# Transformer block with forget-gated attention, gated convolution and gated feed-forward

A Trainium2 kernel in Tile, and a series of changes to it. Each change is traced through the code, then its result is given.

The kernel normalises the input in tiles of 128 rows, transposes them on the tensor engine and forms most of its projections as Strassen-style products over split high and low halves. Results of the projection jobs go to DRAM tiles such as `qk_dram`, `ya_dram` and `sg_dram` and are loaded again later. Attention runs as 24 steps, in which scores, exponentials, transposed probabilities `ptT` and `pv_pair` products overlap, while `filler` slips in quarters of the `branch_a` groups. Output projection and feed-forward follow, with `um` reused as a large buffer. The framework orders reads, writes and slot reuse through the tiles, while `strict` and `pinned` carry engine names for fixed order and `ahead` raises scheduling priority.

## The inputs

The reference program's inputs, by name, type and shape:

~~~text
x: float32 [1, 1024, 1024]
norm_mix_pre: float32 [1, 1024]
norm_mix_post: float32 [1, 1024]
w_in: float32 [1, 1024, 5128]
b_f: float32 [1, 8]
conv_w: float32 [1, 3, 512]
w_branch: float32 [1, 2, 512, 1024]
w_out: float32 [1, 1024, 1024]
norm_ffn_pre: float32 [1, 1024]
norm_ffn_post: float32 [1, 1024]
w_gate_up: float32 [1, 1024, 5632]
w_down: float32 [1, 2816, 1024]
~~~

## The kernel

This version passes the check below. Parts that the changes do not touch are left out, as marked.

~~~python
from collections import defaultdict, deque
from contextlib import ExitStack
from types import SimpleNamespace
import concourse.bass as bass
import concourse.tile as tile
from concourse import mybir
from concourse.masks import make_identity, make_upper_triangular
from concourse._compat import with_exitstack
F32 = mybir.dt.float32
F32R = mybir.dt.float32r
AF = mybir.ActivationFunctionType
ALU = mybir.AluOpType
PSUM = bass.MemoryType.PSUM
DRAM = bass.MemoryType.DRAM
P = 128
S = 1024
D = 1024
KT = D // P
ST = S // P
NC = 512
H = 8
HD = 64
AW = 512
FH = 2816
NF = FH // P
NK = NF // 2
NG = (NK + 1) // 2
EPS = 1e-6
BIG = 1e30
C_Q, C_K, C_V = 0, 512, 1024
C_GB, C_GC, C_HC = 1544, 2056, 2568
C_GATE_C, C_GATE_A = 3080, 4104
VF = AW + H
HV = VF // 2
TAIL = 4
NPRE = 11
# ... lines 37 to 54 left out
):
# ... lines 56 to 59 left out
        def __init__(self, name):
            self.name, self.engine = name, getattr(bass_nc, name)
# ... lines 62 to 78 left out
    def pool(name, bufs=1, side="left", space=None):
        kw = dict(name=name, bufs=bufs)
        if space is not DRAM:
            kw["reuse_waits"] = "tile"
        if space is not None:
            kw["space"] = space
        else:
            kw["side"] = side
        stack = ExitStack()
        ctx.callback(stack.close)
        return stack.enter_context(tc.tile_pool(**kw)), stack.close
    def f32(ap):
        return ap.bitcast(F32)
    def add(o, a, b):
        nc.vector.tensor_tensor(o, a, b, op=ALU.add)
    def sub(o, a, b):
        nc.vector.tensor_tensor(o, a, b, op=ALU.subtract)
    def mul(o, a, b):
        nc.vector.tensor_tensor(o, a, b, op=ALU.mult)
    def pinned(call, *names):
        was, strict[0] = strict[0], names
        call()
        strict[0] = was
    def ahead(call, by=80):
        with tc.high_priority(offset=by):
            call()
    def copy(o, a):
        nc.scalar.activation(o, a, AF.Copy)
    def split(hi, lo, src):
        copy(hi, src)
        sub(lo, src, f32(hi))
# ... lines 110 to 117 left out
    stat.tile([P, 56], F32, name="pad", bufs=1)
    dpool, _ = pool("dram", space=DRAM)
    c_dram = dpool.tile([H, S], F32, name="c_dram")
    v_dram = dpool.tile([S, AW], F32, name="v_dram")
    x2_dram = dpool.tile([S, D], F32, name="x2_dram")
    qk_dram = [dpool.tile([2, P, S], F32, name=f"qk_dram{j}") for j in range(4)]
    ya_dram = [dpool.tile([P, S], F32, name=f"ya_dram{m}") for m in range(4)]
    a_dram = {
        o: [dpool.tile([2, P, NC], F32, name=f"a_dram{o}{g}") for g in range(NG)]
        for o in ("A11", "A12", "A22", "S1", "S2", "S3", "S4")
    }
    pre_dram = [dpool.tile([2, P, NC], F32, name=f"pre_dram{f}") for f in range(NPRE)]
    ri_dram = [dpool.tile([2, S], F32, name=f"ri_dram{j}") for j in range(4)]
    wo_dram = dpool.tile([4, 4, P, 2, NC], F32, name="wo_dram")
    sg_dram = [dpool.tile([2, P, S], F32, name=f"sg_dram{d}") for d in range(8)]
    cw = cpool.tile([P, 4, 4], F32, name="cw")[:, :3, :]
    bf = cpool.tile([P, 2 * H], F32, name="bf")[:, :H]
    ff = cpool.tile([P, ST, H], F32, name="ff")
    ident = cpool.tile([P, P], F32, name="ident")
    make_identity(bass_nc, ident)
    tri = cpool.tile([P, P], F32, name="tri")
    make_upper_triangular(bass_nc, tri)
    ones = cpool.tile([P, P], F32, name="ones")
    nc.vector.memset(ones, 1.0)
    mask = cpool.tile([P, P], F32, name="mask")
    def bcast_row(row, p, **kw):
        g = p.tile([P, row.shape[-1]], F32, **kw)
        nc.sync.dma_start(g, row.partition_broadcast(P))
        return g
    def st_tile(name, w=1):
        return stat.tile([P, w], F32, tag=name, name=name)
    def rms_scale(ssq, rest=None, tile_=st_tile, w=1):
        return rms_finish(*rms_root(ssq, rest, tile_, w), tile_, w)
    def rms_root(ssq, rest=None, tile_=st_tile, w=1):
        va, sq = (tile_(n, w) for n in ("va", "sq"))
        eps = EPS if rest is None else rest
        nc.vector.tensor_scalar(va, ssq, 1.0 / D, eps, op0=ALU.mult, op1=ALU.add)
        if rest is None:
            nc.scalar.activation(sq, va, AF.Sqrt)
        else:
            nc.scalar.activation(sq, ssq, AF.Sqrt, scale=1.0 / D, bias=rest)
        return va, sq
    def rms_finish(va, sq, tile_=st_tile, w=1):
        r0 = tile_("r0", w)
        nc.vector.reciprocal(r0, sq)
        t0, r1 = (tile_(n, w) for n in ("t0", "r1"))
        if w == 1:
            nc.vector.scalar_tensor_tensor(t0, r0, va, r0, op0=ALU.mult, op1=ALU.mult)
        else:
            mul(t0, r0, va)
            mul(t0, t0, r0)
        nc.vector.tensor_scalar(t0, t0, -0.5, 1.5, op0=ALU.mult, op1=ALU.add)
        mul(r1, r0, t0)
        return r1
    zp, z_close = pool("z", side="right")
    def z_tile(name, dt=F32, w=S):
        return zp.tile([P, S], dt, tag="z", name=name, bufs=2)[:, :w]
    h_pool, h_close = pool("h1", side="right")
    def h_pair(name, shape):
        return [h_pool.tile(shape, F32R, name=f"{name}{t}") for t in "hl"]
    hB11 = h_pair("hB11", [P, 4, NC])
    hT12 = h_pair("hT12", [P, 2, 4, NC])
    hB21 = h_pair("hB21", [P, 4, NC])
    hT34 = h_pair("hT34", [P, 2, 4, NC])
# ... lines 182 to 184 left out
    ap.tile([P, 32], F32, name="pad")
# ... lines 186 to 188 left out
    def load_x(st):
        xt = ax.tile([P, D], F32, tag="x", name="xt", bufs=3)
        nc.sync.dma_start(xt, x2d[st * P : (st + 1) * P, :])
        return xt
    wrs = []
    def vf_tile(tag="vf", dt=F32):
        return ap.tile([P, VF + 8], dt, tag=tag, name=tag, bufs=6)[:, :VF]
    def wv_tile():
        k = len(wrs)
        wrs.append(
            ax.tile([P, VF], F32, tag="wr", name="wr", bufs=4) if k < 4 else vf_tile()
        )
    def load_wv(k):
        nc.sync.dma_start(wrs[k], win[k * P : (k + 1) * P, C_V : C_V + VF])
    strict[0] = engines
    ap.tile([P, D], F32, tag="hn", name="room", bufs=2)
# ... lines 205 to 207 left out
    gm = ax.tile([P, D], F32, name="gm")
# ... lines 209 to 221 left out
    wvh, wvl = (
        av.tile([P, KT, 2, HV + 12], F32R, name=n)[:, :, :, :HV] for n in ("wvh", "wvl")
    )
    spin = psa.tile([P, 4, P], F32, tag="mm", name="spin")
    for _ in range(33):
        nc.tensor.transpose(spin[:, 0, :], ident, ident)
    def split_wv(k, halves="hl"):
        wr = wrs[k].rearrange("p (n c) -> p n c", n=2)
        if "h" in halves:
            copy(wvh[:, k], wr)
        if "l" in halves:
            sub(wvl[:, k], wr, f32(wvh[:, k]))
    def norm_sum(st):
        xt = xq.popleft()
        hn = ap.tile([P, D], F32, tag="hn", name="hn", bufs=2)
        ssq = st_tile("ssq")
        nc.scalar.activation(hn, xt, AF.Square, accum_out=ssq)
        return xt, hn, ssq
    def norm_rest(st, xt, hn, rs):
        for c in (n1, n2) if st < 2 else (slice(0, D),):
            nc.vector.scalar_tensor_tensor(
                hn[:, c], xt[:, c], rs, gm[:, c], op0=ALU.mult, op1=ALU.mult
            )
        if st + 3 < ST:
            xq.append(load_x(st + 3))
        return hn
    def norm(st):
        xt, hn, ssq = norm_sum(st)
        return norm_rest(st, xt, hn, rms_scale(ssq))
    hraw = ah.tile([P, KT, NC], F32, name="hraw")
    def turned(hn, q):
        tp = psa.tile([P, 4, P], F32, tag="mm", name="tp")
        for k in range(4):
            kt = 4 * q + k
            nc.tensor.transpose(tp[:, k, :], hn[:, kt * P : (kt + 1) * P], ident)
        return tp
    def upper(st, tps):
        ss = slice(st * P, (st + 1) * P)
        ops = [tuple(t[:, :, ss] for t in b) for b in (hB11, hB21)]
        def rest():
            for q in range(2):
                copy(hraw[:, 4 * q : 4 * q + 4, ss], tps[q])
        return ops, rest
    def turn(st, hn):
        sl = st % 4
        ss = slice(sl * P, (sl + 1) * P)
        tps = [turned(hn, q) for q in range(2)]
        if st < 4:
            ops, rest = upper(st, tps)
            for op, tp in zip(ops, tps):
                split(*op, tp)
            return ops, rest
        b12, b12h, b12l = (
            vf_tile(dt=dt)[:, :NC].rearrange("p (a b) -> p a b", b=P) for dt in (F32, F32R, F32R)
        )
        split(b12h, b12l, tps[0])
        bot = [t[:, :, ss] for t in hB22]
        split(*bot, tps[1])
        copy(b12, tps[0])
        def rest():
            t12, t34 = (
                z_tile(n).rearrange("p (t k s) -> p t k s", t=2, k=4) for n in ("t12", "t34")
            )
            sub(t12[:, 0], b12, hraw[:, 0:4, ss])
            sub(t12[:, 1], tps[1], t12[:, 0])
            sub(t34[:, 0], tps[1], b12)
            sub(t34[:, 1], hraw[:, 4:8, ss], t12[:, 1])
            split(*(t[:, :, :, ss] for t in hT12), t12)
            split(*(t[:, :, :, ss] for t in hT34), t34)
        return [(b12h, b12l), bot], rest
    def w0_tiles():
        return [
            w0.tile([P, KT, P], dt, tag=n, name=n, bufs=1)
            for n, dt in (("r0", F32), ("h0", F32R), ("l0", F32R))
        ]
    PASSES = dict(hh=(0, wvh), lh=(1, wvh), hl=(0, wvl))
    def v_bank():
        return psa.tile([P, 2, NC], F32, tag="pv", name="pv", bufs=2)
    def v_mm(pv, ops, k, which, start=False, stop=False):
        half, w = PASSES[which]
        for n in range(2):
            nc.tensor.matmul(
                pv[:, n, :HV], ops[k // 4][half][:, k % 4, :], w[:, k, n, :],
                start=start, stop=stop,
            )
    def v_out(st, pv):
        vs = av.tile([P, VF + 8], F32, tag="vs", name="vs", bufs=2)[:, :VF]
        copy(vs.rearrange("p (n c) -> p n c", n=2), pv[:, :, :HV])
        nc.gpsimd.dma_start(v_dram[st * P : (st + 1) * P, :], vs[:, :AW])
        return lambda: add(ff[:, st, :], vs[:, AW:VF], bf)
    def v_tile(st, ops, first=None):
        pv = v_bank()
        for k in range(KT):
            src = ops[k // 4]
            for n in range(2):
                mm3(
                    pv[:, n, :HV],
                    (src[0][:, k % 4, :], src[1][:, k % 4, :]),
                    (wvh[:, k, n, :], wvl[:, k, n, :]),
                    k == 0,
                    k == KT - 1,
                )
        if first is not None:
            first()
        v_out(st, pv)()
    def high(op, tp):
        copy(op[0], tp)
    def low(op, tp):
        sub(op[1], tp, f32(op[0]))
    one = norm_sum(0)
    rs0 = rms_scale(one[2])
    split_wv(0, "h")
    hn0 = norm_rest(0, *one[:2], rs0)
    split_wv(0, "l")
    tp0 = [turned(hn0, q) for q in range(2)]
    op0, rest0 = upper(0, tp0)
    high(op0[0], tp0[0])
    low(op0[0], tp0[0])
    split_wv(1, "h")
    split_wv(1, "l")
    one = norm_sum(1)
    split_wv(2, "h")
    root = rms_root(one[2])
    split_wv(3, "h")
    high(op0[1], tp0[1])
    for k in range(4, KT):
        split_wv(k, "h")
    rs1 = rms_finish(*root)
    hn1 = norm_rest(1, *one[:2], rs1)
    pv0 = v_bank()
    def v0(k, which, **kw):
        v_mm(pv0, op0, k, which, **kw)
    split_wv(2, "l")
    low(op0[1], tp0[1])
    for k in range(2):
        v0(k, "hh", start=k == 0)
    v0(0, "hl")
    for k in range(2):
        v0(k, "lh")
    v0(1, "hl")
    for k in (2, 3):
        v0(k, "hh")
        v0(k, "lh")
    v0(4, "hh")
    tp1 = [turned(hn1, q) for q in range(2)]
    v0(2, "hl")
    v0(4, "lh")
    for k in (5, 6, 7):
        for which in ("hh", "lh"):
            v0(k, which)
    op1, rest1 = upper(1, tp1)
    for k in (3, 4):
        split_wv(k, "l")
        v0(k, "hl")
    high(op1[0], tp1[0])
    low(op1[0], tp1[0])
    high(op1[1], tp1[1])
    split_wv(5, "l")
    low(op1[1], tp1[1])
    for k in (6, 7):
        split_wv(k, "l")
    pv1 = v_bank()
    def v1(k, which, **kw):
        v_mm(pv1, op1, k, which, **kw)
    for which in ("hh", "lh", "hl"):
        for k in range(4):
            v1(k, which, start=which == "hh" and k == 0)
    v0(5, "hl")
    for which in ("hh", "lh"):
        for k in range(4, KT):
            v1(k, which)
    rest0()
    hn = norm(2)
    three = norm_sum(3)
    cur = turn(2, hn)
    for k in (6, 7):
        v0(k, "hl", stop=k == 7)
    ff0 = v_out(0, pv0)
    rest1()
    for k in range(4, KT):
        v1(k, "hl", stop=k == 7)
    hn = norm_rest(3, *three[:2], rms_scale(three[2]))
    ff1 = v_out(1, pv1)
    strict[0] = ("vector", "scalar")
    for st in range(2, ST):
        ops, rest = cur
        if st + 1 < ST:
            cur = turn(st + 1, hn)
        if st + 2 < ST:
            hn = norm(st + 2)
        if st == 2:
            ff0()
            ff1()
            sub(mask, tri, ident)
            nc.vector.tensor_scalar(mask, mask, BIG, None, op0=ALU.mult)
        if st == 3:
            pinned(
                lambda: nc.sync.dma_start(cw, conv_w[0].rearrange("t (c p) -> p t c", p=P)),
                "sync",
            )
        if st + 3 == ST:
            ax_close()
            w0, w0_close = pool("w0", side="right")
            r0, h0, l0 = w0_tiles()
            nc.sync.dma_start(r0, win[:, C_Q : C_Q + P].rearrange("(k p) m -> p k m", p=P))
            split(h0, l0, r0)
        if st + 1 == ST:
            strict[0] = ("vector", "scalar")
        v_tile(st, ops, rest if st + 1 == ST else None)
        if st + 1 < ST:
            rest()
        if st > 2:
            strict[0] = ()
    ah_close()
    av_close()
# ... lines 437 to 439 left out
    def flat(t):
        return t.rearrange("p a b -> p (a b)")
    def kblk(t):
        return t.rearrange("p (a b) -> p a b", b=P)
    def wtile(tag, bufs, dt=F32, shape=(P, KT, P)):
        return wpool.tile(list(shape), dt, tag=tag, name=tag, bufs=bufs)
    def raw_t():
        return wtile("raw", 3)
    def hi_t():
        return wtile("hi", 4, F32R)
    def lo_t():
        return wtile("lo", 3, F32R)
    def s4_t():
        return wtile("s4", 1, F32, (P, 4, P))
    def s4h_t():
        return wtile("s4h", 2, F32R, (P, 4, P))
    def s4l_t():
        return wtile("s4l", 2, F32R, (P, 4, P))
    def kmaj(src):
        return src.rearrange("(k p) m -> p k m", p=P)
    LO, UP = slice(0, 4), slice(4, 8)
    def prep_first(src1, there=None):
        if there is None:
            r1 = raw_t()
            nc.sync.dma_start(r1, kmaj(src1))
            h1, l1 = hi_t(), lo_t()
            split(h1, l1, r1)
        else:
            r1, h1, l1 = there
        return dict(A11=(h1[:, LO], l1[:, LO]), A12=(h1[:, UP], l1[:, UP])), r1
    def prep_rest(src2, r1, behind=False):
        r2 = raw_t()
        nc.sync.dma_start(r2, kmaj(src2))
# ... lines 473 to 492 left out
    def prep_pair(src1, src2):
        w, r1 = prep_first(src1)
        return {**w, **prep_rest(src2, r1)}
    def prep_rest_alone(src1, src2):
        r1 = raw_t()
        nc.sync.dma_start(r1, kmaj(src1))
        return prep_rest(src2, r1, True)
    def bank(psp, name):
        return psp.tile([P, NC], F32, tag="mm", name=name)
    def prod(ps, w, b, first):
        (ah, al), (bh, bl) = w, b
        kw = {} if first else dict(skip_group_check=True)
        for k in range(4):
            mm3(
                ps,
                (ah[:, k, :], al[:, k, :]),
                (bh[:, k, :], bl[:, k, :]),
                first and k == 0,
                k == 3,
                **kw,
            )
    def t_(tmp, name):
        return tmp.tile([P, NC], F32, tag=name, name=name)
    def strassen_firsts(ws, hb, psp, tmp):
# ... lines 517 to 523 left out
        return list(zip(b1s, p1s))
    def strassen(w, hb, psp, tmp, p1=None, mid=None):
        b1 = None
        if p1 is None:
# ... lines 528 to 555 left out
        def more(self):
            if self.srcs and len(self.q) < 2:
                self.q.append(self.prep(*self.srcs.popleft()))
# ... lines 559 to 566 left out
    def wcols(c0):
        return win[:, c0 : c0 + P]
# ... lines 569 to 575 left out
    def forget_sums():
        tmp = s4_t().rearrange("p a b -> p (a b)").rearrange("p (n s h) -> n p s h", n=8, s=ST)
        names = ["na", "ea", "u1", "ln", "d1", "ru", "logf", "pre"]
        def ft(name):
            return tmp[names.index(name)]
        na = ft("na")
        nc.vector.scalar_tensor_tensor(na, ff, -1.0, ff, op0=ALU.mult, op1=ALU.min)
        ea = ft("ea")
        nc.scalar.activation(ea, na, AF.Exp)
        u1 = ft("u1")
        nc.vector.tensor_scalar(u1, ea, 1.0, None, op0=ALU.add)
        ln = ft("ln")
        nc.scalar.activation(ln, u1, AF.Ln)
        d1 = ft("d1")
        nc.vector.tensor_scalar(d1, u1, -1.0, None, op0=ALU.add)
        sub(d1, ea, d1)
        ru = ft("ru")
        nc.vector.reciprocal(ru, u1)
        mul(d1, d1, ru)
        add(ln, ln, d1)
        logf = ft("logf")
        nc.vector.scalar_tensor_tensor(logf, ff, 0.0, ln, op0=ALU.min, op1=ALU.subtract)
        pre = ft("pre")
        nc.gpsimd.memset(pre[:, 0, :], 0.0)
        for st in range(1, ST):
            add(pre[:, st, :], pre[:, st - 1, :], logf[:, st - 1, :])
        return logf, pre
    def forget_store(logf, pre):
        cps = bank(psm, "cps")[:, : ST * H].rearrange("p (s h) -> p s h", s=ST)
        nc.tensor.matmul(cps, tri, logf, start=True, stop=False)
        nc.tensor.matmul(cps, ones, pre, start=False, stop=True)
        cs_ = t0_.tile([P, H, ST], F32, name="cs_")
        copy(cs_, cps.rearrange("p s h -> p h s"))
        return cs_
    def forget_turn(cs_):
        ctp = bank(psm, "ctp")[:, :P]
        nc.tensor.transpose(ctp[: H * ST, :], cs_.rearrange("p h s -> p (h s)"), ident)
        cT = t0_.tile([H * ST, P], F32, name="cT")
        copy(cT, ctp[: H * ST, :])
        nc.gpsimd.dma_start(c_dram.rearrange("h (s p) -> (h s) p", p=P), cT)
    def cb_of(j, e, again=False):
        key = j, e, again
        if key not in cbs:
            p = t1 if j % 2 and not again else t0_
            cbs[key] = bcast_row(c_dram[2 * j + e], p, tag="cb", name="cb", bufs=2)
        return cbs[key]
    cbs, qks, stacks, vs_, rsums = {}, {}, {}, {}, {}
    def k_load(j):
        kl = flat(lo_t()) if j % 2 else z_tile("kl", F32R)
        nc.sync.dma_start(f32(kl), qk_dram[j][1])
        qks[j] = [None, kl]
    def q_load(j):
        qks[j][0] = flat(raw_t()) if j else z_tile("q0")
        nc.sync.dma_start(qks[j][0], qk_dram[j][0])
    def qk_tiles(j):
        stacks[j] = flat(hi_t()), flat(lo_t()), flat(hi_t()), qks[j][1]
# ... lines 632 to 642 left out
    def load_v(j):
        if j:
            t = t1.tile([P, ST, P], F32, tag="v", name="v", bufs=2)
# ... lines 646 to 651 left out
    def qk(j, i):
# ... lines 653 to 655 left out
        sps = [pss.tile([P, 2, NC], F32, tag="S", name="sp", bufs=2) for _ in range(1 + wide)]
# ... lines 657 to 673 left out
    def row_of(j, i, e):
        return cb_of(j, e, j == 3 and i > 3)
# ... lines 676 to 680 left out
    def p_tile(t, e):
        if (t, e) not in ps_:
            if t == 1:
                ps_[t, e] = flat(wtile("sx", 1) if e else raw_t())
            else:
                ps_[t, e] = (t1 if t % 2 else t0_).tile([P, S], F32, tag="p", name="pt", bufs=2)
        return ps_[t, e]
    def p_cols(t, i, e):
        o = sum(x + 1 for x in steps[t][1] if x > i) * P
        return p_tile(t, e)[:, o : o + (i + 1) * P]
    def row_max(t, i, e):
        j = steps[t][0]
        n = (i + 1) * P
        sp, b = sps[t, i][e]
        cb = row_of(j, i, e)
        pt, nm = p_cols(t, i, e), st_tile("nm")
        if n <= NC:
            args = pt, sp[:, b, :n], cb[:, :n]
        else:
            args = (
                pt.rearrange("p (b k) -> p b k", b=2),
                sp[:, :, : n // 2],
                cb[:, :n].rearrange("p (b k) -> p b k", b=2),
            )
        nc.vector.tensor_tensor_reduce(
            *args, 1.0, 3e38, op0=ALU.add, op1=ALU.min, accum_out=nm
        )
        nms[t, i, e] = nm
    def expo(t, i, e):
        c = e * ST + i
        pt = p_cols(t, i, e)
        nc.scalar.activation(
            pt, pt, AF.Exp, bias=nms.pop((t, i, e)), scale=-1.0,
            accum_out=rsums[steps[t][0]][:, c : c + 1],
        )
    def turn_bank(t, e, half, engine):
        n = sum(i + 1 for i in steps[t][1])
        ks = range(4 * half, min(4 * half + 4, n))
        if not ks:
            return
        if (t, e) not in ptTs:
            ptTs[t, e] = (
                t1.tile([P, ST, P], F32, tag="pT", name="ptT", bufs=4)
                if t
                else raw_t()
            )
        tps = pss.tile([P, 4, P], F32, tag="T", name="tps", bufs=2)
        for k in ks:
            nc.tensor.transpose(
                tps[:, k - ks[0], :], ps_[t, e][:, k * P : (k + 1) * P], ident
            )
        o, a = ptTs[t, e][:, ks[0] : ks[-1] + 1, :], tps[:, : len(ks), :]
        def drain():
            if engine == "ACT":
                copy(o, a)
            else:
                nc.vector.tensor_copy(o, a)
        return drain
    steps = [(j, r) for j in range(3) for r in ((7,), (6,), (5,), (4,), (3, 2), (1, 0))]
    steps += [(3, r) for r in ((3, 2), (1, 0), (7,), (6,), (5,), (4,))]
    NU = len(steps)
    sps, nms, ps_, ptTs = {}, {}, {}, {}
    def step_qk(t):
        j, rows_ = steps[t]
        if j not in rsums:
            rsums[j] = t0_.tile([P, 4 * ST], F32, tag="rsum", name="rsum", bufs=2)[:, : 2 * ST]
        for i in rows_:
            sps[t, i] = qk(j, i)
    def last_pair(w):
        ma, mb = (pst.tile([P, NC], F32, tag=t, name=t) for t in ("ma", "mb"))
        def pr(ps, a, b, first):
            prod(ps, w[a], h1b[b], first)
# ... lines 753 to 817 left out
    def do(f, *args):
        return lambda: f(*args)
    zts = {}
    h1b = [hB11, hB21, hB22]
    for hh, hl in (hT12, hT34):
        h1b += [(hh[:, b], hl[:, b]) for b in range(2)]
    for ij, (kind, j, _, _) in enumerate(jobs):
        mid = None
        if ij in side:
            cut, store = side.pop(ij)
            mid = do(pinned, cut, "vector", "scalar")
        if ij == 2:
            logf_pre = forget_sums()
        if ij == 4:
            cs_ = forget_store(*logf_pre)
        if ij == 5:
            forget_turn(cs_)
        if ij < 2:
            if ij == 0:
                r1 = raw_t()
                nc.sync.dma_start(r1, kmaj(wcols(jobs[1][2])))
                t0_.tile([P, S], F32, tag="p", name="room", bufs=2)
                h1, l1 = (
                    kblk(t0_.tile([P, S], F32R, tag="cb", name=n, bufs=2)) for n in ("h1", "l1")
                )
                split(h1, l1, r1)
                heads = [prep_first(None, t) for t in ((r0, h0, l0), (r1, h1, l1))]
                for _ in range(2):
# ... lines 846 to 867 left out
        if kind == "qk":
            so = pp.tile([P, NC], F32, tag="so", name="so")
# ... lines 870 to 877 left out
        elif kind == "gb":
            for m, parts in ((j, (c11, c12)), (j + 1, (c21, c22))):
                zt = zts.pop(m)
                for n in range(2):
                    o = n * NC
                    ot = pp.tile([P, NC], F32, tag="so", name="ot")
# ... lines 884 to 886 left out
                    for t in (1, 0):
                        back = 2 - t
                        skip = 0 if n else back
                        nc.vector.scalar_tensor_tensor(
                            ot[:, skip:], zt[:, o + skip - back : o + NC - back],
                            cw[:, t, m : m + 1], ot[:, skip:],
                            op0=ALU.mult, op1=ALU.add,
                        )
                    yt = ot if parts[n] is c11 else parts[n]
                    mul(yt, ot, parts[n])
                    nc.gpsimd.dma_start(ya_dram[m][:, o : o + NC], yt)
        else:
            so = c11
            strict[0] = ()
            if ij < len(jobs) - 1:
                so = pp.tile([P, NC], F32, tag="so", name="so")
                nc.scalar.activation(so, c11, AF.Sigmoid)
                for t in (c12, c21, c22):
                    nc.scalar.activation(t, t, AF.Sigmoid)
            for r, c, t in ((0, n1, so), (0, n2, c12), (1, n1, c21), (1, n2, c22)):
                nc.gpsimd.dma_start(sg_dram[j][r, :, c], t)
        if mid is not None:
# ... lines 909 to 915 left out
    um = um_pool.tile([P, KT, S], F32, name="um")
    yb_pool, yb_close = pool("yb", side="right")
    yb = yb_pool.tile([P, 4, S], F32, name="yb")
    tp_, tp_close = pool("att3")
    def halves_of(n):
        return [
            tp_.tile([P, 4, NC], F32R, tag=f"y{t}{n}", name=f"y{t}{n}", bufs=1) for t in "hl"
        ]
    ya2 = [halves_of(n) for n in range(2)]
    def sg_tile():
        return tp_.tile([P, NC], F32, tag="sg", name="sg", bufs=4)
# ... lines 927 to 936 left out
    def halve(hi, lo, src):
        copy(hi, src)
        return lambda: sub(lo, src, f32(hi))
    def split_ya(n, m):
        yh, yl = ya2[n]
        return halve(yh[:, m, :], yl[:, m, :], yas.pop((n, m)))
# ... lines 943 to 948 left out
    def load_sg(d):
        for n, ns in enumerate((n1, n2)):
            sgs[d, n] = sg_tile()
            nc.sync.dma_start(sgs[d, n], sg_dram[d][0][:, ns])
    def split_wa(d):
        wh, wl = s4h_t(), s4l_t()
        r, was[d] = was[d], (wh, wl)
        return halve(wh, wl, r)
    def branch_a(d, n, psp, tag):
        ns = (n1, n2)[n]
        ps = psp.tile([P, NC], F32, tag=tag, name="pba")
# ... lines 960 to 966 left out
    FILL = [(d, n) for n in range(2) for d in range(2)]
    FILL += [(d, n) for d in range(2, 6) for n in range(2)] + [(6, 0)]
    def filler():
        for d, n in FILL:
            yield from branch_a(d, n, pst, "mb")
    invs, rbs = {}, {}
    def inverse(j):
        invs[j] = st_tile("ri", 2 * ST)
        nc.vector.reciprocal(invs[j], rsums[j])
    def inverse_rows(j, psp, tag, bufs=1):
        tr = psp.tile([P, 4, P], F32, tag=tag, name="tr", bufs=bufs)[: 2 * ST, 0, :]
        nc.tensor.transpose(tr, invs[j], ident)
        def drain():
            rT = t1.tile([2 * ST, P], F32, tag="rT", name="rT", bufs=2)
            nc.vector.tensor_copy(rT, tr)
            for e in range(2):
                nc.sync.dma_start(
                    ri_dram[j][e].rearrange("(i p) -> i p", p=P), rT[e * ST : (e + 1) * ST, :]
                )
            rb = rbs[j] = tp_.tile([P, S], F32, tag="rb", name="rb", bufs=1)
            for e in range(2):
                nc.sync.dma_start(
                    rb[e * HD : (e + 1) * HD, :], ri_dram[j][e].partition_broadcast(HD)
                )
        return drain
    po = [None]
    def pv_pair(t):
        j, rows_ = steps[t]
        k0 = 0
        for i in rows_:
            if i % 4 == 3:
                po[0] = pst.tile([P, 4, P], F32, tag="ma", name="po")
            for k in range(i + 1):
                for e in range(2):
                    nc.tensor.matmul(
                        po[0][e * HD : (e + 1) * HD, i % 4, :],
                        vs_[j][:, k, e * HD : (e + 1) * HD],
                        ptTs[t, e][:, k0 + k, :],
                        start=(k == 0),
                        stop=(k == i),
                    )
            k0 += i + 1
            if i % 4 == 0:
                copy(
                    yb[:, j, i * P : (i + 4) * P].rearrange("p (a b) -> p a b", a=4),
                    po[0],
                )
    def divide(j, n):
        ns = (n1, n2)[n]
        mul(yb[:, j, ns], yb[:, j, ns], rbs[j][:, ns])
    fill = filler()
    units = {7: 2, 8: 2, 9: 4, 10: 4, 11: 4}
    units |= {12: 3, 13: 1, 14: 2, 15: 2, 16: 4, 17: 4}
    units |= {18: 2, 19: 2, 20: 3, 21: 1, 22: 2, 23: 2, 24: 4, 25: 4}
    wbr = {}
    wbh, wbl = [], []
    def load_kv(j):
        cb_of(j, 0)
        cb_of(j, 1)
        k_load(j)
        load_v(j)
    def load_wb(k):
        wbr[k] = flat(wtile("sx", 1) if k == 3 else raw_t())
        nc.sync.dma_start(wbr[k], w_branch[0, 1][k * P : (k + 1) * P, :])
# ... lines 1031 to 1041 left out
        (6, 0, 0), (6, 0, 1), (7, 0, 2), (7, 0, 3), (8, 1, 0), (9, 1, 1), (9, 1, 2), (9, 1, 3),
    ):
        cuts[t].append(do(split_ya, n, m))
    for d, t in enumerate((6, 8, 11, 13, 17, 20, 23, 25)):
        cuts[t].append(do(split_wa, d))
    for k, t in enumerate((20, 22, 24, 25)):
        cuts[t].append(do(split_wb, k))
    at[2].append(do(q_load, 1))
    for t, j in ((7, 2), (13, 3)):
        at[t] += [do(load_kv, j), do(q_load, j)]
    for t, n, m in ((2, 0, 0), (3, 0, 2), (3, 1, 0), (6, 1, 2)):
        at[t].append(do(load_ya, n, m))
    for d, t in enumerate((2, 6, 8, 11, 13, 17, 20, 23)):
        at[t].append(do(load_wa, d))
    for d, t in enumerate((3, 6, 10, 11, 15, 17, 21, 24)):
        at[t].append(do(load_sg, d))
    at[18] += [do(cb_of, 3, 0, True), do(cb_of, 3, 1, True)]
    for k in range(4):
        at[19].append(do(load_wb, k))
    rows = {9: 0, 14: 1, 20: 2}
    for t, j in rows.items():
        at[t - 1].append(do(inverse, j))
        for n in range(2):
            at[t + 2 + n].append(do(divide, j, n))
    load_kv(1)
    for t in range(2, NU + 2):
        turned = None
        now = groups(t) if t < NU else ([], [])
        back = t - 1 if t <= NU else None
        wide = back and sum(i + 1 for i in steps[back][1]) > 6
        if t < NU:
            step_qk(t)
        if t > 6:
            pv_pair(t - 2)
        if t in rows:
            turned = inverse_rows(rows[t], pst, "mb")
        if t == NU + 1:
            turned = inverse_rows(3, pss, "T", 2)
        if back:
            da = turn_bank(back, 0, 0, "ACT")
            db = turn_bank(back, 0, 1, "DVE")
            da()
        if t <= 6:
            pv_pair(t - 2)
        for i, e in now[0]:
            row_max(t, i, e)
        if t < NU and len(steps[t][1]) > 1:
# ... lines 1089 to 1144 left out
    def x_tile(n, p=None):
        return (p or wx).tile([P, 2, 4, NC], F32R, tag=f"x{n}", name=f"x{n}", bufs=1)
    def both(t):
        return t[:, 0], t[:, 1]
    wo = [None] * 7
    def load_wo(o, k):
        nc.sync.dma_start(f32(wo[o][:, :, k, :]), wo_dram[o - T1, k])
# ... lines 1152 to 1159 left out
    PAIRS = ST // 2
    firsts, s3 = [None] * PAIRS, [None] * PAIRS
    def blocks(i):
        a, b = (slice(t * P, (t + 1) * P) for t in (2 * i, 2 * i + 1))
        return um[:, LO, a], um[:, UP, a], um[:, LO, b], um[:, UP, b]
# ... lines 1165 to 1174 left out
    def minus(i, o, a, b, op=ALU.subtract):
        e = nc.vector if i else nc.gpsimd
        e.tensor_tensor(o, a, b, op=op)
    def sums(i, t):
        a11, a12, a21, a22 = blocks(i)
        s3[i] = t
# ... lines 1181 to 1184 left out
    for n in range(2):
        ns = slice(n * NC, (n + 1) * NC)
        for d in range(KT):
# ... lines 1188 to 1196 left out
            ps = psm.tile([P, NC], F32, tag="mm", name="pbb")
# ... lines 1198 to 1224 left out
    def st2(name, bufs=2):
        return ep.tile([P, 2], F32, tag=name, name=name, bufs=bufs)
    def scale2(ssq):
        return rms_scale(ssq, None, lambda n, w: st2(n), 2)
    def square(src, acc):
        junk = ep.tile([P, NC], F32, tag="junk", name="junk")
        nc.scalar.activation(junk, src, AF.Square, accum_out=acc)
    sx = wtile("sx", 1)
    for i in range(1, PAIRS):
        first_ops(i, hi_t(), lo_t())
        sums(i, ep.tile([P, 4, P], F32, name="s3") if i == 3 else sx[:, 4 * i - 4 : 4 * i])
    def load_xt(st):
        xt = ep.tile([P, D], F32, name="xt") if st % 3 == 2 else z_tile("xt")
# ... lines 1238 to 1244 left out
    def first(i):
        b1s[i] = pk.tile([P, NC], F32, tag="p1", name="p1")
        prod(b1s[i], firsts[i]["A11"], wob[B11], True)
        t = raw_t() if i < 3 else ep.tile([P, KT, P], F32, name="keep")
        keeps.append(flat(t))
        copy(keeps[i][:, n2], b1s[i])
# ... lines 1251 to 1270 left out
    def p_s2(i):
        prod(b1s[i], rests[i]["S2"], wob[T2], False)
        copy(keeps[i][:, n2], b1s[i])
    def p_s1(i):
        b3s[i] = bank(psm, "b3")
        prod(b3s[i], rests[i]["S1"], wob[T1], True)
    def p_s3(i):
        prod(b1s[i], rests[i]["S3"], wob[T3], False)
        c22s[i] = t_(fe, "c22")
        def keep():
            copy(c22s[i], b1s[i])
            add(c22s[i], c22s[i], b3s[i])
        ahead(keep)
        square(c22s[i], qbs[i][:, 1:2])
    def p_s4(i):
        prod(b3s[i], rests[i]["S4"], wob[B22], False)
        add(keeps[i][:, n2], keeps[i][:, n2], b3s[i])
        square(keeps[i][:, n2], qbs[i][:, 0:1])
    def p_a22(i):
        prod(b1s[i], rests[i]["A22"], wob[T4], False)
        square(b1s[i], qas[i][:, 1:2])
    def e_norm(i):
        qa = qas[i]
        add(qa, qa, qbs[i])
        rs = scale2(qa)
        tt = keeps[i], ep.tile([P, D], F32, tag="t", name="tt", bufs=1)
# ... lines 1297 to 1317 left out
    def e_turn(i):
        for e in range(2):
            st = 2 * i + e
            ss = slice(st * P, (st + 1) * P)
            for q in range(2):
                tp = psm.tile([P, 4, P], F32, tag="mm", name="tp")
                def turns():
                    for k in range(4):
                        kt = 4 * q + k
                        nc.tensor.transpose(
                            tp[:, k, :], turned[i][e][:, kt * P : (kt + 1) * P], ident
                        )
                pinned(turns, "tensor")
                ahead(lambda: copy(um[:, 4 * q : 4 * q + 4, ss], tp))
    for step in (0, 1, 2, 3):
        first(step)
        if step:
            second(step - 1)
    second(PAIRS - 1)
    wo[B22] = x_tile(0)
    wob[B22] = both(wo[B22])
    for k in (0, 2):
        w = ep.tile([P, D], F32, tag="t", name="wr", bufs=1)
        cut_wo(w, ((B22, 4 + k, n2), (B22, 5 + k, n2)))
    def f_src(f):
        return wgu[:, f * P : (f + 1) * P], wgu[:, FH + f * P : FH + (f + 1) * P]
    FIRSTS = [*range(2, NPRE), 0, 1]
    begun, kept = {}, {}
    def f_begin(n, b1, p1):
        f = FIRSTS[n]
        w, _ = prep_first(f_src(f)[0])
        prod(b1, w["A11"], hb[B11], True)
        copy(p1, b1)
        if f > 1:
            nc.gpsimd.dma_start(pre_dram[f][0], p1)
        begun[n] = w, b1, p1
    def f_end(n, c11):
        f = FIRSTS[n]
        w, b1, p1 = begun.pop(n)
        prod(b1, w["A12"], hb[B21], False)
        copy(c11, b1)
        if f > 1:
            nc.gpsimd.dma_start(pre_dram[f][1], c11)
# ... lines 1361 to 1364 left out
    def half_split(b, i):
        ss = slice(2 * i * P, (2 * i + 2) * P)
        split(hb[b][0][:, :, ss], hb[b][1][:, :, ss], um[:, (LO, UP)[b], ss])
# ... lines 1368 to 1404 left out
    def begin_early(f):
        if f == 2:
            raw_t()
        f_begin(f, pk.tile([P, NC], F32, tag="p1", name="b1"), early[f])
    def end_early(f):
        f_end(f, flat(s4_t()))
# ... lines 1411 to 1427 left out
    hch = hc_pool.tile([P, 4, NC], F32R, name="hch")
    hcl = hc_pool.tile([P, 4, NC], F32R, name="hcl")
    hb[B22] = hch, hcl
    def first_tile(n, name, slot):
        f = FIRSTS[n]
        return um[:, slot, (n1, n2)[f]] if f < 2 else t_(fp, name)
    for n in range(4, NPRE + 1):
        if n < NPRE:
            f_begin(n, bank(psm, "b1"), first_tile(n, "c21", 7))
        if n > 4:
            f_end(n - 1, first_tile(n - 1, "c12", 6))
        if n < 8:
            h2_sums(n - 4)
        if n == 8:
            for sl in range(4):
                a = slice(sl * P, (sl + 1) * P)
                b = slice(NC + sl * P, NC + (sl + 1) * P)
                split(hch[:, :, a], hcl[:, :, a], um[:, UP, b])
    wd = wdn.rearrange("(k h p) d -> h p k d", h=2, p=P)
    def pairs_of(t):
        return flat(t).rearrange("p (a b) -> p a b", a=2)
    def y_slot(f):
        return um[:, 4 * (f // 2 % 2) + f % 2, :]
    def y_sums(k):
        y1, y2 = y_slot(2 * k), y_slot(2 * k + 1)
        u = um[:, 4 * (k % 2) + 2 : 4 * (k % 2) + 4, :].rearrange("p a (b c) -> p (a b) c", b=2)
        ops = dict(A11=y1[:, n1], A12=y2[:, n1], A22=y2[:, n2])
        ops |= {f"S{n + 1}": u[:, n] for n in range(4)}
# ... lines 1456 to 1500 left out
    gfo = gp.tile([P, D], F32, name="gfo")
    tl = [gp.tile([P, 2, NC], F32, name=f"tl{g}") for g in range(NG)]
    gp.tile([P, D], F32, tag="x2", name="room", bufs=4)
    gp.tile([P, 2, NC], F32, tag="graw", name="room", bufs=4)
    tk = [gp.tile([P, 2, NC], F32, name=f"tk{g}") for g in range(NG)]
    count = {"raw": 0, "ops": 1}
    SETS = TAIL
    def cut(t, g):
        return t[:, : min(2, NK - 2 * g)]
    def g_tile(tag, bufs, dt=F32):
        return gp.tile([P, 2, NC], dt, tag=tag, name=tag, bufs=bufs)
# ... lines 1512 to 1544 left out
            def then():
                load_w(1, n2, g, l)
                sub(k, l, k)
            return k, then
        if o == "B22":
            def then():
                load_w(0, n1, g, l)
                sub(l, k, l)
# ... lines 1553 to 1579 left out
    def banks():
        return [bank(psm, "pd") for _ in range(4)]
# ... lines 1582 to 1607 left out
    def quarter(slot):
        return [um[:, slot + sl // 2, (sl % 2) * NC : (sl % 2 + 1) * NC] for sl in range(4)]
    p1, c22, c11, c12 = (quarter(s_) for s_ in (4, 6, 0, 2))
    def wide(name, w=4):
        return gp.tile([P, w], F32, name=name)
    sums = {n: wide(f"sum_{n}") for n in ("c11", "c12", "c22", "c21", "both", "rest")}
    wide("pad", 80)
    def sq_scale(o, c, key, sl):
        junk = gp.tile([P, NC], F32, tag="junk", name="junk", bufs=2)
        nc.scalar.activation(junk, c, AF.Square, accum_out=sums[key][:, sl : sl + 1])
        mul(o, c, gfo[:, n1 if key in ("c11", "c21") else n2])
    def load_x2(tile_):
        xt = gp.tile([P, D], F32, tag="x2", name="x2t", bufs=4)
        nc.sync.dma_start(xt, x2_dram[tile_ * P : (tile_ + 1) * P, :])
        return xt
    def finish(tile_, xt, rs, parts):
        for ns, c in parts:
            nc.vector.scalar_tensor_tensor(c, c, rs, xt[:, ns], op0=ALU.mult, op1=ALU.add)
            nc.sync.dma_start(o2d[tile_ * P : (tile_ + 1) * P, ns], c)
    rs0, xts0 = [], []
    def rows_0(sl):
        if sl == 0:
            for t in range(4):
                xts0.append(load_x2(t))
                sq_scale(c12[t], c12[t], "c12", t)
            add(sums["both"], sums["c11"], sums["c12"])
            rs0.append(rms_scale(sums["both"], None, wide, 4))
        finish(sl, xts0[sl], rs0[0][:, sl : sl + 1], ((n1, c11[sl]), (n2, c12[sl])))
    xts1 = []
    def rows_1(sl):
        xts1.append(load_x2(4 + sl))
        sq_scale(c22[sl], c22[sl], "c22", sl)
        if sl == 3:
            nc.vector.tensor_scalar(
                sums["rest"], sums["c22"], 1.0 / D, EPS, op0=ALU.mult, op1=ALU.add
            )
    def last(sl):
        sq_scale(p1[sl], xb[sl], "c21", sl)
        one = slice(sl, sl + 1)
        rs = rms_scale(sums["c21"][:, one], sums["rest"][:, one])
        finish(4 + sl, xts1[sl], rs, ((n2, c22[sl]), (n1, p1[sl])))
    def to(dst, how, *src):
        return lambda sl: how(dst[sl], *(t[sl] for t in src))
    pinned(lambda: ready.extend(prep_down(*jobs_d.popleft()) for _ in range(2)), "sync")
    xb = banks()
    product(xb, True, to(p1, copy, xb))
    nc.sync.dma_start(gfo, norm_ffn_post[0].partition_broadcast(P))
    yb_ = banks()
    product(yb_, True, to(c11, add, p1, yb_))
    zb = banks()
    product(zb, True, to(c22, copy, zb))
# ... lines 1659 to 1669 left out
_INS = [
# ... lines 1671 to 1673 left out
_OUTS = [((1, S, D), "float32")]
def kernel(**inputs):
# ... lines 1676 to 1684 left out
    for name in _INS:
        a = _np.ascontiguousarray(inputs[name])
        arrays[f"in_{name}_dram"] = a
        args.append(
            nc.dram_tensor(
# ... lines 1690 to 1692 left out
    for i, (shape, dtype) in enumerate(_OUTS):
        dt = _mybir.dt.from_np(_np.dtype(dtype))
        args.append(nc.dram_tensor(f"out_{i}_dram", shape, dt, kind="ExternalOutput").ap())
# ... lines 1696 to 1700 left out
~~~

## The check

Each version is built for the chip and then run in the instruction-level simulator with its race detector on. The run must end, and the outputs must be finite and agree with the reference within bounds. A version can fail by a data race (a PSUM bank conflict among them), a semaphore race, a deadlock, NaN or inf, wrong values, a read of memory that it has not written, or a refusal by the build. The simulator fills memory that was never written with NaN and refuses most reads of bytes that still belong to an earlier tile. Tile gives a tile its slot at its first write; tiles of one tag take their slots in the order in which the code first writes them, while other ready work may be reordered; a deadlock over slots is found when the kernel is built.

## Change 1, to the kernel above

~~~diff
--- before.py
+++ after.py
@@ -605,13 +605,11 @@
         nc.tensor.matmul(cps, tri, logf, start=True, stop=False)
         nc.tensor.matmul(cps, ones, pre, start=False, stop=True)
         cs_ = t0_.tile([P, H, ST], F32, name="cs_")
-        copy(cs_, cps.rearrange("p s h -> p h s"))
-        return cs_
-    def forget_turn(cs_):
+        nc.vector.tensor_copy(cs_, cps.rearrange("p s h -> p h s"))
         ctp = bank(psm, "ctp")[:, :P]
         nc.tensor.transpose(ctp[: H * ST, :], cs_.rearrange("p h s -> p (h s)"), ident)
         cT = t0_.tile([H * ST, P], F32, name="cT")
-        copy(cT, ctp[: H * ST, :])
+        nc.vector.tensor_copy(cT, ctp[: H * ST, :])
         nc.gpsimd.dma_start(c_dram.rearrange("h (s p) -> (h s) p", p=P), cT)
     def cb_of(j, e, again=False):
         key = j, e, again
@@ -826,12 +824,15 @@
         if ij in side:
             cut, store = side.pop(ij)
             mid = do(pinned, cut, "vector", "scalar")
+        if ij == 1:
+            pinned(
+                lambda: nc.sync.dma_start(cw, conv_w[0].rearrange("t (c p) -> p t c", p=P)),
+                "sync",
+            )
         if ij == 2:
             logf_pre = forget_sums()
         if ij == 4:
-            cs_ = forget_store(*logf_pre)
-        if ij == 5:
-            forget_turn(cs_)
+            forget_store(*logf_pre)
         if ij < 2:
             if ij == 0:
                 r1 = raw_t()
~~~

The change folds forget_turn into forget_store, so that the cs_ and cT copies run on nc.vector in job 4, and adds a second load of cw at job 1. Two things are to be checked: whether the "cps" and "ctp" banks of psm get their slots in job 4 without a circular wait, and whether the second write of cw is ordered against every read of cw.

`cps` and `ctp` both come from `bank`, which takes a tile of tag "mm" in `psm`. Two matmuls write `cps`, and `nc.vector.tensor_copy(cs_, ...)` is its only reader. The transpose into `ctp` reads `cs_`, so it runs after that copy, when the slot of `cps` is free again. `cps` takes its slot at the head of job 4 in the kernel above too, so `ctp` needs no more than the slot that `cps` hands back. The copy into `cT` waits for the transpose alone, and the store to `c_dram` follows in the same call. No circle forms.

`cw` is one tile of `cpool`, written at `st == 3` and now again at `ij == 1` by the same load of `conv_w`. The second write takes no new slot. The "gb" branch reads it as `cw[:, t, m : m + 1]`. The framework records every access to the tile: the second load waits for the first load and for any earlier tap, and each later tap waits for the second load. Both loads bring the same values, so the taps read the right weights.

Verdict: it passes the check.

Result: the version passed the check.

## Change 2, to the kernel above

~~~diff
--- before.py
+++ after.py
@@ -610,7 +610,7 @@
     def forget_turn(cs_):
         ctp = bank(psm, "ctp")[:, :P]
         nc.tensor.transpose(ctp[: H * ST, :], cs_.rearrange("p h s -> p (h s)"), ident)
-        cT = t0_.tile([H * ST, P], F32, name="cT")
+        cT = t0_.tile([H * ST, P], F32, tag="cT", name="cT")
         copy(cT, ctp[: H * ST, :])
         nc.gpsimd.dma_start(c_dram.rearrange("h (s p) -> (h s) p", p=P), cT)
     def cb_of(j, e, again=False):
@@ -720,7 +720,7 @@
             return
         if (t, e) not in ptTs:
             ptTs[t, e] = (
-                t1.tile([P, ST, P], F32, tag="pT", name="ptT", bufs=4)
+                t1.tile([P, ST, P], F32, tag="pT", name="ptT", bufs=6)
                 if t
                 else raw_t()
             )
@@ -977,7 +977,7 @@
         tr = psp.tile([P, 4, P], F32, tag=tag, name="tr", bufs=bufs)[: 2 * ST, 0, :]
         nc.tensor.transpose(tr, invs[j], ident)
         def drain():
-            rT = t1.tile([2 * ST, P], F32, tag="rT", name="rT", bufs=2)
+            rT = t0_.tile([H * ST, P], F32, tag="cT", name="rT")[: 2 * ST]
             nc.vector.tensor_copy(rT, tr)
             for e in range(2):
                 nc.sync.dma_start(
@@ -1015,9 +1015,13 @@
         ns = (n1, n2)[n]
         mul(yb[:, j, ns], yb[:, j, ns], rbs[j][:, ns])
     fill = filler()
-    units = {7: 2, 8: 2, 9: 4, 10: 4, 11: 4}
-    units |= {12: 3, 13: 1, 14: 2, 15: 2, 16: 4, 17: 4}
-    units |= {18: 2, 19: 2, 20: 3, 21: 1, 22: 2, 23: 2, 24: 4, 25: 4}
+    units = {7: 2, 8: 2, 9: 1, 10: 3, 11: 4, 12: 4}
+    units |= {13: 1, 14: 3, 15: 1, 16: 3, 17: 4, 18: 4}
+    units |= {19: 1, 20: 3, 21: 1, 22: 3, 23: 4, 24: 4, 25: 4}
+    def due(t):
+        if t < 8:
+            return [t - 2]
+        return [t - 3, t - 2] if t % 2 else []
     wbr = {}
     wbh, wbl = [], []
     def load_kv(j):
@@ -1042,7 +1046,7 @@
         (6, 0, 0), (6, 0, 1), (7, 0, 2), (7, 0, 3), (8, 1, 0), (9, 1, 1), (9, 1, 2), (9, 1, 3),
     ):
         cuts[t].append(do(split_ya, n, m))
-    for d, t in enumerate((6, 8, 11, 13, 17, 20, 23, 25)):
+    for d, t in enumerate((6, 8, 12, 14, 17, 20, 23, 25)):
         cuts[t].append(do(split_wa, d))
     for k, t in enumerate((20, 22, 24, 25)):
         cuts[t].append(do(split_wb, k))
@@ -1058,7 +1062,7 @@
     at[18] += [do(cb_of, 3, 0, True), do(cb_of, 3, 1, True)]
     for k in range(4):
         at[19].append(do(load_wb, k))
-    rows = {9: 0, 14: 1, 20: 2}
+    rows = {9: 0, 15: 1, 21: 2}
     for t, j in rows.items():
         at[t - 1].append(do(inverse, j))
         for n in range(2):
@@ -1072,7 +1076,8 @@
         if t < NU:
             step_qk(t)
         if t > 6:
-            pv_pair(t - 2)
+            for u in due(t):
+                pv_pair(u)
         if t in rows:
             turned = inverse_rows(rows[t], pst, "mb")
         if t == NU + 1:
@@ -1082,7 +1087,8 @@
             db = turn_bank(back, 0, 1, "DVE")
             da()
         if t <= 6:
-            pv_pair(t - 2)
+            for u in due(t):
+                pv_pair(u)
         for i, e in now[0]:
             row_max(t, i, e)
         if t < NU and len(steps[t][1]) > 1:
~~~

The change gives ptT six buffers, runs pv_pair mostly for two steps on every odd t, moves units, rows and some split_wa calls to match, and puts rT in cT's slot. Two things are to be checked: whether pv_pair reads each ptT tile before its slot is needed again, and whether no branch_a group is open in pst's "mb" bank where inverse_rows takes tr.

From step 1 on, `turn_bank` gives each attention step two `ptT` tiles, so six buffers hold three steps. Loop step t transposes step t - 1. For t above 6 `pv_pair` stands before `turn_bank`. `due` gives 5 at t = 7, nothing at t = 8, 6 and 7 at t = 9, and so on to 22 and 23 at t = 25, so every step is read once. At t = 9 the tiles of 6, 7 and 8 fill the six slots. Those of 9, made at t = 10, take slots of 6, whose readers stand in t = 9. Each slot is read out by earlier code before it is needed again.

`tr` and `pba` share tag "mb" of `pst`, and `tr` has `bufs=1`. `FILL` has 13 groups and `units` adds up to 52, four units a group. Nothing is drawn from `fill` before `inverse_rows` within a step. The units drawn before steps 9, 15 and 21 are 4, 20 and 36, all multiples of four. At each of the three, the last group is complete and the next has not begun, so `tr` gets the bank.

Verdict: it passes the check.

Result: the version passed the check.

## Change 3, on top of change 2

~~~diff
--- before.py
+++ after.py
@@ -1046,7 +1046,7 @@
         (6, 0, 0), (6, 0, 1), (7, 0, 2), (7, 0, 3), (8, 1, 0), (9, 1, 1), (9, 1, 2), (9, 1, 3),
     ):
         cuts[t].append(do(split_ya, n, m))
-    for d, t in enumerate((6, 8, 12, 14, 17, 20, 23, 25)):
+    for d, t in enumerate((6, 7, 11, 13, 17, 20, 23, 25)):
         cuts[t].append(do(split_wa, d))
     for k, t in enumerate((20, 22, 24, 25)):
         cuts[t].append(do(split_wb, k))
@@ -1062,7 +1062,7 @@
     at[18] += [do(cb_of, 3, 0, True), do(cb_of, 3, 1, True)]
     for k in range(4):
         at[19].append(do(load_wb, k))
-    rows = {9: 0, 15: 1, 21: 2}
+    rows = {9: 0, 14: 1, 20: 2}
     for t, j in rows.items():
         at[t - 1].append(do(inverse, j))
         for n in range(2):
~~~

The change moves split_wa for d = 1, 2 and 3 one step earlier and inverse_rows for jobs 1 and 2 to steps 14 and 20. Two things are to be checked: whether branch_a has finished with the s4h_t and s4l_t slots that split_wa(2) takes at step 11, and whether no branch_a group is open in pst's "mb" bank where inverse_rows takes tr.

`s4h_t` and `s4l_t` have two slots each, so `split_wa(2)` at step 11 takes the slots of d = 0. `FILL` has 13 groups and `units` adds up to 52, four units a group. The last group on d = 0 is (0, 1), units 9 to 12, and `units` reaches 8 after step 10 and 12 in step 11. The split waits for products of its own step. Those products read the old halves and not the new ones, so no tile of this split holds them back.

`tr` at step 14 is a "mb" tile of `pst` with `bufs=1`, the tag that `filler` hands to `pba`. Steps 7 to 13 draw 2 + 2 + 1 + 3 + 4 + 4 + 1 = 17 units: four whole groups and one unit of (2, 0). Its `pba` holds the slot until its other three units and the read of the sum, all drawn after `inverse_rows`. By the Trainium skill's TensorE page, matmuls start and complete in program order; with the code's order kept on the tensor engine, those products stay behind the transpose that waits for their bank. Step 20, after 33 units, repeats the fault but comes later.

Verdict: it deadlocks.

Result: the version deadlocked.

~~~text
DeadlockException: Deadlock detected!
Tile tr_4707 (needed by I-4708, InstMatmult from kernel.py::64) is waiting for a slot of tag 'mb' of pool 'pst' (bufs=1); all of that tag's slots are held by pba_4655.
If the tiles on a line above must be live at the same time, raise bufs= for their tag or give some of them another tag.
  line 1702, in kernel: with _tile.TileContext(nc) as tc:
~~~

## Change 4, to the kernel above

~~~diff
--- before.py
+++ after.py
@@ -892,9 +892,8 @@
                             cw[:, t, m : m + 1], ot[:, skip:],
                             op0=ALU.mult, op1=ALU.add,
                         )
-                    yt = ot if parts[n] is c11 else parts[n]
-                    mul(yt, ot, parts[n])
-                    nc.gpsimd.dma_start(ya_dram[m][:, o : o + NC], yt)
+                    mul(ot, ot, parts[n])
+                    nc.gpsimd.dma_start(ya_dram[m][:, o : o + NC], ot)
         else:
             so = c11
             strict[0] = ()
@@ -1277,10 +1276,8 @@
     def p_s3(i):
         prod(b1s[i], rests[i]["S3"], wob[T3], False)
         c22s[i] = t_(fe, "c22")
-        def keep():
-            copy(c22s[i], b1s[i])
-            add(c22s[i], c22s[i], b3s[i])
-        ahead(keep)
+        copy(c22s[i], b1s[i])
+        add(c22s[i], c22s[i], b3s[i])
         square(c22s[i], qbs[i][:, 1:2])
     def p_s4(i):
         prod(b3s[i], rests[i]["S4"], wob[B22], False)
@@ -1328,7 +1325,7 @@
                             tp[:, k, :], turned[i][e][:, kt * P : (kt + 1) * P], ident
                         )
                 pinned(turns, "tensor")
-                ahead(lambda: copy(um[:, 4 * q : 4 * q + 4, ss], tp))
+                copy(um[:, 4 * q : 4 * q + 4, ss], tp)
     for step in (0, 1, 2, 3):
         first(step)
         if step:
~~~

The change always forms the gated product in ot and stores ot to ya_dram, and removes ahead from the copies in p_s3 and e_turn. Two things are to be checked: whether each "so" slot stays held until the ya_dram store has read ot, and whether the copies in p_s3 and e_turn still drain b1s and tp before those banks are written again.

In the "gb" branch each pass over `n` makes one `ot` of tag "so". The taps accumulate into it, `mul(ot, ot, parts[n])` overwrites it element for element, and `nc.gpsimd.dma_start` reads it into `ya_dram[m]`. That store is now the last access of every `ot`. The framework frees a tile only after all its accessors, so the first write of the next tile in its slot waits for the store. For its data the store waits for the `mul` alone, so each slot comes back.

`ahead` wraps its call in `tc.high_priority(offset=by)`, which changes scheduling priority and carries no dependency. In `p_s3` the copy reads `b1s[i]` after the S3 products, and the next write of that bank, the `prod` in `p_a22`, waits for this read. The Trainium skill's PSUM page allows a synchronised read of a partial sum inside a group. In `e_turn` four transposes write each `tp` and the copy into `um` reads it. The "mm" slot passes on only after that copy, which needs its transposes and earlier accesses of its `um` block. Both banks are drained before reuse.

Verdict: it passes the check.

Result: the version passed the check.

## Change 5, on top of change 2

~~~diff
--- before.py
+++ after.py
@@ -1055,14 +1055,14 @@
         at[t] += [do(load_kv, j), do(q_load, j)]
     for t, n, m in ((2, 0, 0), (3, 0, 2), (3, 1, 0), (6, 1, 2)):
         at[t].append(do(load_ya, n, m))
-    for d, t in enumerate((2, 6, 8, 11, 13, 17, 20, 23)):
+    for d, t in enumerate((2, 6, 8, 12, 14, 17, 20, 23)):
         at[t].append(do(load_wa, d))
-    for d, t in enumerate((3, 6, 10, 11, 15, 17, 21, 24)):
+    for d, t in enumerate((3, 6, 11, 12, 16, 18, 22, 24)):
         at[t].append(do(load_sg, d))
     at[18] += [do(cb_of, 3, 0, True), do(cb_of, 3, 1, True)]
     for k in range(4):
         at[19].append(do(load_wb, k))
-    rows = {9: 0, 15: 1, 21: 2}
+    rows = {9: 0, 14: 1, 20: 2}
     for t, j in rows.items():
         at[t - 1].append(do(inverse, j))
         for n in range(2):
~~~

The change moves load_wa for d = 3 and 4 and several load_sg calls to later steps, and inverse_rows for jobs 1 and 2 to steps 14 and 20. Two things are to be checked: whether no branch_a group is open in pst's "mb" bank where inverse_rows takes tr, and whether each sg tile is loaded before branch_a reads it, within four buffers.

`inverse_rows` takes `tr` with tag "mb" of `pst` and `bufs=1`, and `filler` passes the same pool and tag to `branch_a` for `pba`. `FILL` has 13 groups and `units` adds up to 52, four units a group. The units drawn before step 14 are 2 + 2 + 1 + 3 + 4 + 4 + 1 = 17, so (2, 0) has begun with one unit and its `pba` holds the slot.

At step 14 the transpose into `tr` waits for that slot. The slot comes back after the group's remaining three units and the read of the sum, and these are drawn after `inverse_rows`. The Trainium skill's TensorE page states that matmuls start and complete in program order; with the code's order kept on the tensor engine, the three units stay behind the transpose, which waits for them. Step 20, reached after 33 units with (4, 0) open, has the same fault but lies behind this one.

Four "sg" buffers hold two values of d. `load_sg(2)` at step 11 reuses two slots that are free by then, since the groups (0, 0) and (1, 0) end in steps 8 and 10, and (2, 0) starts at step 13. That order is sound; the kernel stops at `tr`.

Verdict: it deadlocks.

Result: the version deadlocked.

~~~text
DeadlockException: Deadlock detected!
Tile tr_4701 (needed by I-4702, InstMatmult from kernel.py::64) is waiting for a slot of tag 'mb' of pool 'pst' (bufs=1); all of that tag's slots are held by pba_4652.
If the tiles on a line above must be live at the same time, raise bufs= for their tag or give some of them another tag.
  line 1702, in kernel: with _tile.TileContext(nc) as tc:
~~~
